# A change to a kernel

A Trainium2 kernel in Tile. Each change is traced through the code before it is run; then its result is given, and at the end why.

## The inputs

From the reference program:

~~~python
D_MODEL = 1024
BATCH = 1
SEQ = 256
DEPTH = 2
N_GROUPS = 4
GROUP_HEADS = 4
GROUP_WIDTH = D_MODEL // N_GROUPS
HEAD_DIM = GROUP_WIDTH // GROUP_HEADS
MIX_WIDTH = N_GROUPS * GROUP_WIDTH
CONV_WIDTH = 3
RWKV_DECAY_RANK = 64
RWKV_ICLR_RANK = 64
RWKV_GATE_RANK = 128
RWKV_GN_EPS = 64e-5
RET_CHUNK = 128
MLA_Q_RANK = 384
MLA_KV_RANK = 128
MLA_NOPE = 64
MLA_ROPE = 32
MLA_V = 64
ATTN_BLOCK = 128
D_FF = 2816
ROPE_BASE = 10000.0
NORM_EPS = 1e-6
MAX_POS_OFFSET = 4096
IN_SPLITS = (
    GROUP_WIDTH, GROUP_WIDTH, GROUP_WIDTH,
    GROUP_WIDTH, GROUP_WIDTH, GROUP_WIDTH,
    RWKV_DECAY_RANK, RWKV_DECAY_RANK,
    RWKV_ICLR_RANK, RWKV_ICLR_RANK,
    RWKV_GATE_RANK,
    GROUP_WIDTH, GROUP_WIDTH, GROUP_WIDTH, GROUP_WIDTH,
    MLA_Q_RANK, MLA_KV_RANK + MLA_ROPE,
)
IN_WIDTH = sum(IN_SPLITS)
N_MIXERS = 2
N_POOL_LAYERS = (DEPTH + 1) // 2
N_DN_LAYERS = DEPTH // 2
RMS_EPS = 1e-6
POOL_WINDOWS = (2, 4, 8, 16)
POOL_GROUPS = len(POOL_WINDOWS)
DN_CONV = 4
def setup_inputs(seed=0):
    out = dict(first_inputs(seed))
    for name, value in second_inputs(seed + 1).items():
        if name != "x":
            out[name + "_2"] = value
    return out
def setup_inputs(seed=0):
    import zlib
    import numpy as np
    out = dict(_drawn_inputs(seed))
    spreads = {}
    factors = {'rwkv_w2_f': 22.199,
     'rwkv_w2_b': 8.0,
     'rwkv_a2_b': 2.682,
     'rwkv_k_k': 87.629,
     'rwkv_lnx_b': 5.166,
     'ret_gn_g': 3.316,
     'mla_q_a_norm': 8.0,
     'mla_kv_a_norm': 4.969,
     'moe_router_b_2': 5.485,
     'rwkv_k_a': 2.718,
     'rwkv_lnx_g': 2.687}
    for name, (base, spread) in spreads.items():
        noise = np.random.default_rng([zlib.crc32(name.encode()), seed]).standard_normal(out[name].shape)
        drawn = base * np.exp(spread * noise) if base else spread * noise
        out[name] = __import__('jax').numpy.asarray(drawn.astype(out[name].dtype))
    for name, factor in factors.items():
        out[name] = (out[name] * factor).astype(out[name].dtype)
    return out
~~~

## The kernel

This version passes the check below. Parts that the changes do not touch are left out, as marked.

~~~python
from contextlib import ExitStack
import numpy as np
import concourse.bass as bass
import concourse.tile as tile
from concourse import mybir
F32 = mybir.dt.float32
F32R = mybir.dt.float32r
I32 = mybir.dt.int32
BF16 = mybir.dt.bfloat16
AF = mybir.ActivationFunctionType
OP = mybir.AluOpType
AX = mybir.AxisListType
PSUM = bass.MemoryType.PSUM
P = 128
S = 256
D = 1024
DT = D // P
FFT = 2816 // P
NE = 8
# ... lines 20 to 32 left out
        n += w
    return n
NPV = _pv_layout()
WAVE, FST, FB, FC = 0.8, 0.25, 1.2, 1.2
HA, HB = 100, 200
PRJ, OTH, GRP = (2, 3, 0), (2, 3, 0), ((2,), (3, 0))
LAT = 0.6, 0.6
GP = ('EX', 'B0', 'R1')
DQ = 1
EPT, RPT = ("wA", "SK1"), ("wA", "wA")
# ... lines 43 to 49 stand in the diff
    n = 0
    def add(name, a):
        nonlocal n
        a = np.asarray(a, np.float64)
        assert a.shape[0] == P
        _CC[name] = (n, a.shape[1])
        n += a.shape[1]
        cols.append(a)
    i = np.arange(P)
    add("ident", np.eye(P))
# ... lines 60 to 62 left out
    sel = np.zeros((P, P))
    for r in range(32):
        for off in (0, 32, 64, 96):
            sel[r, off + r] = 1.0
            sel[32 + r, off + r] = 1.0
    add("sel", sel)
    lv = []
    for b in range(7):
        w = 1 << b
        t, s = i[:, None], i[None, :]
        m = (t // (2 * w) == s // (2 * w)) & (t % (2 * w) >= w) & (s % (2 * w) < w)
        lv += [np.eye(P) - m, np.eye(P) - m.T]
# ... lines 75 to 81 stand in the diff
    inv_m = (10000.0 ** (-np.arange(half_m) / half_m)).astype(np.float32)
    rp = np.zeros((P, 12))
    for p in range(P):
        rp[p, 0:3] = (inv_r[p % 32], 0.25, 1.0)
        rp[p, 3:6] = (inv_r[p % 32], 0.0, -1.0 if p % 64 < 32 else 1.0)
        j = p % 16
        if p < 64:
            rp[p, 6:9] = (0.0, 0.25, 1.0)
        elif p < 96:
            rp[p, 6:9] = (inv_m[j], 0.25, 1.0)
# ... lines 92 to 95 left out
        elif p < 64:
# ... lines 97 to 105 left out
    for gi, w in enumerate((2, 4, 8, 16)):
# ... lines 107 to 122 left out
def _padcols(w, n):
    return np.concatenate([w, np.zeros((w.shape[0], n - w.shape[1]), w.dtype)], 1)
_DN_ORDER = [(p, g) for p in "kvz" for g in range(2)]
def _pack_ffn(g, u, d):
    gu = np.stack([_tiles(g), _tiles(u)], 1).reshape(-1, P, P)
    return np.concatenate([_chunks(gu), _chunks(_tiles(d).reshape(-1, P, P))], 0)
def _pack(inp):
    f = {k: np.asarray(v) for k, v in inp.items()}
    out = {}
    out["x"] = np.ascontiguousarray(f["x"][0].T.reshape(DT, P, S).transpose(1, 0, 2))
# ... lines 133 to 138 left out
    for l in range(2):
# ... lines 140 to 144 left out
        rest = {2: sec[11:15], 3: [sec[15], sec[16][:, :128], _padcols(np.concatenate([kr, krs], 1), P)], 0: sec[0:3]}
        order = sec[6:11] + [sec[4], sec[3], sec[5]] + [w for m in PRJ for w in rest[m]]
        win.append(_chunks(_tiles(np.concatenate(order, 1)).reshape(-1, P, P)))
        t = _tiles(f["w_out"][l])
        wout.append(np.concatenate([_chunks(t[:, [2 * m + p for m in g for p in range(2)]].reshape(-1, P, P)) for g in GRP + ((1,),)], 0))
# ... lines 150 to 168 left out
    pg = f["pool_w_group_2"][0]
# ... lines 170 to 175 left out
    order = [t for p, g in _DN_ORDER for t in parts[p](g)]
# ... lines 177 to 201 left out
class _K:
    def __init__(self, tc, A, out):
        self.tc, self.nc, self.A, self.out = tc, tc.nc, A, out
        self.uid = 0
        self.last_mm = {}
    def T(self, pool, shape, tag, dt=F32):
        self.uid += 1
        return pool.tile(shape, dt, name=f"{tag}_{self.uid}", tag=tag)
    def v(self, key):
        return self.nc.gpsimd if key in GP else self.nc.vector
    def mm(self, tile_, out, lhsT, rhs, start, stop):
        ins = self.nc.tensor.matmul(out, lhsT=lhsT, rhs=rhs, start=start, stop=stop)
        key = id(tile_)
        prev = self.last_mm.get(key)
        if start and prev is not None and prev[0] is tile_:
            self.tc.add_manual_dep(
                ins.ins, prev[1].ins.name,
                mybir.DependencyInfo(mybir.DependencyClass.NoSync, mybir.DependencyReason.DATA),
                reason="one open group in a bank")
        self.last_mm[key] = (tile_, ins)
        return ins
    def mm3(self, tile_, out, w, x, start, stop):
        (wh, wl), (xh, xl) = w, x
# ... lines 225 to 227 left out
    def tr(self, out, in_):
        self.nc.tensor.transpose(out, in_, self.c("ident"))
    def c(self, name):
        n, w = _CC[name]
        for lo, hi, t in self.cparts:
            if lo <= n and n + w <= hi:
                return t[:, n - lo:n - lo + w]
        raise KeyError(name)
# ... lines 236 to 238 left out
    def load_consts(self, pool, first, last, tag, eng=None, after=None):
# ... lines 240 to 251 left out
    def raw(self):
        if self.once:
            return self.T(self.once.pop(0), [P, 1024], "raw")
        self.nraw += 1
        return self.T(self.rawp[self.nraw % len(self.rawp)], [P, 1024], "raw")
    def load_half(self, ap, j, parts=1):
        if self.ahead:
            return self.ahead.pop(0)
        raw = self.raw()
        n = 1024 // parts
        for i in range(parts):
            self.nc.sync.dma_start(raw[:, i * n:i * n + n], ap[j, :, i * n:i * n + n])
        return raw
    def halves(self, raw, parts=1):
        nc = self.nc
        hi = self.T(self.hip, [P, 1024], "hi", F32R)
        lo = self.T(self.lop, [P, 1024], "lo", F32R)
        n = 1024 // parts
        for i in range(parts):
            c = slice(i * n, i * n + n)
            nc.scalar.activation(hi[:, c], raw[:, c], AF.Copy)
            nc.vector.tensor_tensor(lo[:, c], raw[:, c], hi[:, c].bitcast(F32), OP.subtract)
        return hi, lo
    def chunk(self, ap):
        raws, self.head = self.head or [self.load_half(ap, j) for j in range(2)], None
        return [self.halves(r) for r in raws]
    def stream(self, chunks):
        st = {"i": 0, "w": None}
# ... lines 280 to 288 left out
    def split(self, src, hi, lo, scale=None):
        nc = self.nc
        if scale is None:
            nc.scalar.activation(hi, src, AF.Copy)
            nc.vector.tensor_tensor(lo, src, hi.bitcast(F32), OP.subtract)
        else:
            nc.scalar.activation(hi, src, AF.Copy, scale=scale)
            nc.vector.scalar_tensor_tensor(lo, src, scale, hi.bitcast(F32), OP.mult, OP.subtract)
# ... lines 297 to 303 left out
            self.mm(tile_, dst[:, t * P:t * P + P], lhsT, self.c("ident"), True, True)
# ... lines 305 to 337 left out
    def ffn(self, w, gname, gi, half, extra=None):
        nc = self.nc
        XS, rs, rb = self.prep(gname, gi)
        with ExitStack() as st:
            hp = st.enter_context(self.tc.tile_pool(name=f"hp{self.uid}", bufs=1))
            ft = st.enter_context(self.tc.tile_pool(name=f"ft{self.uid}", bufs=2))
            nxt = self.stream([w[j] for j in range(33)])
            H = []
            for j in range(FFT):
# ... lines 347 to 353 left out
                sl = self.T(ft, [P, S], "sl")
# ... lines 355 to 371 left out
    def rope_tables(self, pool):
        nc = self.nc
        with self.tc.tile_pool(name="rope", bufs=1) as rp:
            pi = self.T(rp, [P, S], "pi", I32)
            nc.sync.dma_start(pi, self.A["pos"].partition_broadcast(P))
            pf = self.T(rp, [P, S], "pf")
# ... lines 378 to 403 left out
    def inverse(self, YP, lvl, Q):
# ... lines 405 to 410 left out
        for b in range(7):
            ps, p4 = bank(4)
# ... lines 413 to 425 left out
            else:
                j = int(b == 0)
                ps, p4 = bank(4)
# ... lines 429 to 459 left out
        for _ in self.weave(*gens):
            pass
    def proj_steps(self, nxt, XS, rb, n, dst, bank=None):
# ... lines 463 to 477 left out
        for _ in self.proj_steps(*args):
# ... lines 479 to 522 left out
    def rwkv(self, l, cols, R, K, V, WA, GD, lw, pool):
# ... lines 524 to 556 left out
        nc.scalar.activation(SF, SF, AF.Exp, scale=KAPPA)
# ... lines 558 to 571 left out
        ps = self.sbank()
        for p in range(2):
            self.mm(ps, b3(ps)[:, p, :], lw[:, 512 + p * P:512 + p * P + P], SGD, True, True)
        G = self.T(pool, [P, 2, S], "G")
# ... lines 576 to 582 left out
        SQ = self.T(pool, [P, 2, S], "SQ")
# ... lines 584 to 610 left out
        self.v('S').tensor_tensor(f4(KS), w4(KD, 0), w4(KD, 1), OP.add)
# ... lines 612 to 634 left out
        ps = self.sbank()
# ... lines 636 to 644 left out
        YF = self.T(pool, [P, 2, S], "YF")
        S0, RH, YP, Qs = {}, {}, {}, {}
        def chunk(d, wave):
            c = wave if d == 0 else 1 - wave
            return c, [d * 4 + p * 2 + c for p in range(2)]
        def score(d, wave, src, dst):
            _, ix = chunk(d, wave)
# ... lines 652 to 659 left out
        def values(d, wave):
            c, _ = chunk(d, wave)
# ... lines 662 to 670 left out
            elif d == 0:
                both = self.T(pool, [P, 2, S], "SQ")
                RH[0, 1], RH[1, 1] = both[:, 0, :], both[:, 1, :]
            nc.scalar.activation(RH[d, wave], ps[:, 0:S], AF.Copy, scale=-1.0)
            src, dst = ps[:, S:], YF[:, c, :]
# ... lines 676 to 680 left out
        def state(d):
            _, ix = chunk(d, 0)
            ps = self.sbank()
            p4 = ps.rearrange("p (a b) -> p a b", a=4)
# ... lines 685 to 698 left out
        def unit(d, wave):
# ... lines 700 to 714 left out
            U = us[wave][:, d, :]
# ... lines 716 to 737 left out
            src, dst = ps[:, 0:S], YF[:, c, :]
            nc.vector.tensor_tensor(dst, dst, src, OP.add)
        def first(d):
# ... lines 741 to 745 left out
        def rest():
# ... lines 747 to 760 left out
        for _ in waves():
            yield WAVE / FST
        y8 = YF.rearrange("p t (a b) -> p (t a) b", b=64)
        SQ = self.T(pool, [P, 8, 64], "SQ")
# ... lines 765 to 771 left out
        ps = self.sbank()
# ... lines 773 to 780 left out
    def retention(self, l, U, pool):
# ... lines 782 to 785 left out
        halves = []
# ... lines 787 to 792 left out
        for j in range(2):
            src, t = U[:, 2 * j:2 * j + 2, :], halves[j]
# ... lines 795 to 832 left out
        SQ = self.T(pool, [P, 2, S], "QA")
# ... lines 834 to 842 left out
    def mla(self, l, U, lw, pool):
# ... lines 844 to 846 left out
        _, rq = self.norm(self.sumsq([U[:, j, :] for j in range(3)]), 384, 1e-6)
        _, rk = self.norm(self.sumsq([U[:, 3, :]]), 128, 1e-6)
# ... lines 849 to 856 left out
        raws = [self.raw(), self.raw()]
# ... lines 858 to 862 left out
        ps = self.sbank()
# ... lines 864 to 867 left out
        scale = float(np.float32(96.0 ** -0.5))
        O = self.T(pool, [P, 2, S], "mO")
        ps = self.sbank()
# ... lines 871 to 874 left out
        for pr in range(2):
# ... lines 876 to 888 left out
            for hh in range(2):
# ... lines 890 to 908 left out
                p4 = ps.rearrange("p (a b) -> p a b", a=2)
# ... lines 910 to 935 left out
    def mix(self, l):
        nc, tc = self.nc, self.tc
        XS, rs, rb = self.prep("mix_norm", l * 8)
        with ExitStack() as st:
# ... lines 940 to 957 left out
            U = self.T(pool, [P, 9, S], "Ua")
# ... lines 959 to 1009 left out
    def pool_mix(self):
        nc, tc = self.nc, self.tc
        with ExitStack() as st:
# ... lines 1013 to 1018 left out
            for k in range(DT):
                hl = (self.T(self.xp, [P, S], f"xh{k}", F32R), self.T(self.xp, [P, S], f"xl{k}", F32R))
# ... lines 1021 to 1048 left out
            def window(gi, uT):
# ... lines 1050 to 1056 left out
                hl = (self.T(pool, [P, 2, S], f"pmh{gi}", F32R), self.T(pool, [P, 2, S], f"pml{gi}", F32R))
                self.split(ps.rearrange("p (a b) -> p a b", a=2), *hl)
                ms[gi] = hl
            for gi in range(4):
# ... lines 1061 to 1063 left out
                for k in range(DT):
                    c = slice(k % 4 * S, k % 4 * S + S)
                    wh, wl = (a[:, c] for a in w[k // 4])
# ... lines 1067 to 1086 left out
    def deltanet(self, outer):
# ... lines 1088 to 1093 left out
        with ExitStack() as st:
            pool = st.enter_context(tc.tile_pool(name="dn", bufs=1))
            p2 = st.enter_context(tc.tile_pool(name="dn2", bufs=2))
            p4 = st.enter_context(tc.tile_pool(name="dn4", bufs=3))
            first = st.enter_context(ExitStack())
            f1, f2, f3 = [first.enter_context(tc.tile_pool(name=f"df{n}", bufs=n, side="right")) for n in (1, 2, 3)]
# ... lines 1100 to 1105 left out
            EX, KQ, C, IR, EQ, YP, LQ, KN = {}, [], [], [], [], {}, {}, []
# ... lines 1107 to 1109 left out
            def gates():
                raw = self.T(pool, [P, P], "ba_raw")
# ... lines 1112 to 1126 left out
                    nc.tensor.transpose(ps[:, t * 16:t * 16 + 16], BF[:, t * P:t * P + P], self.c("ident")[0:16, 0:16])
# ... lines 1128 to 1168 left out
            def conv(cols, dst):
                raw = self.T(f3, [P, 2, S + 3], "cv")
# ... lines 1171 to 1223 left out
            def values(hg):
                for pr in (2 * hg, 2 * hg + 1):
# ... lines 1226 to 1232 left out
                    for hh in range(2):
                        for t in range(2):
                            nc.scalar.activation(VI[hg][:, o + hh, t, :], b4(ps)[:, hh * 2 + t, :], AF.Copy,
                                                 scale=IR[hg][:, t, o + hh:o + hh + 1])
# ... lines 1237 to 1243 left out
            def feed():
# ... lines 1245 to 1249 left out
                self.ringb = outer.enter_context(tc.tile_pool(name="rawb", bufs=NRB, side="right"))
# ... lines 1251 to 1334 left out
            ys, ahead = [None] * DT, []
# ... lines 1336 to 1366 left out
    def route(self, ys, pool, keep):
# ... lines 1368 to 1370 left out
        HH = self.T(keep, [P, 2, D], "HH", F32R)
        HL = self.T(keep, [P, 2, D], "HL", F32R)
        ACC = self.T(keep, [P, 2, D], "ACC")
# ... lines 1374 to 1377 left out
        low = self.T(pool, [P, NE, NE], "low")
        rev = self.c("rev8")
# ... lines 1380 to 1388 left out
        for n in range(DT):
# ... lines 1390 to 1394 left out
            nc.scalar.activation(sq, self.X[n], AF.Square)
            xg = self.T(pool, [P, S], f"hn{n % 4}")
            nc.scalar.activation(xg, self.X[n], AF.Copy, scale=self.pv("norm_ffn_g_2", 8 + n))
            if 0 < n < DT - 1:
                nc.vector.tensor_tensor(acc, acc, sq, OP.add)
            for t in range(2):
                self.mm(pl[t], pl[t][:, 0:NE], xg[:, t * P:t * P + P], rtw[:, n, :], n == 0, n == DT - 1)
            if n == DT - 1:
                for t in range(2):
                    for i, src in enumerate((acc, sq)):
                        self.mm(pn, pn[:, t:t + 1], src[:, t * P:t * P + P], self.c("ones")[:, 0:1], i == 0, i == 1)
# ... lines 1406 to 1408 left out
            if n % 4 == 3:
                o = slice((n // 4) * 512, (n // 4) * 512 + 512)
                for t in range(2):
                    self.split(pt[t], HH[:, t, o], HL[:, t, o])
        ms = self.T(pool, [P, 2], "ms")
        nc.vector.tensor_scalar(ms, pn[:, 0:2], 1.0 / D, 1e-6, OP.mult, OP.add)
        RS = self.T(keep, [P, 2], "RS")
        nc.gpsimd.tensor_tensor(RS, ms, self.mhalf[:, 0:2], OP.pow)
        lg = self.T(pool, [P, 2, NE], "lg")
        for t in range(2):
            nc.vector.scalar_tensor_tensor(lg[:, t, :], pl[t][:, 0:NE], RS[:, t:t + 1], self.prow[:, 16:24], OP.mult, OP.add)
        for half in range(2):
            pt = [self.sbank() for t in range(2)]
            for n in range(4):
                turn(self.X[half * 4 + n], pt, n)
            for t in range(2):
                nc.scalar.activation(ACC[:, t, half * 512:half * 512 + 512], pt[t], AF.Copy)
        def v(tag):
            return self.T(pool, [P, 2, NE], tag)
        cmp = self.T(pool, [P, 2, NE, NE], "cmp")
        tie = self.T(pool, [P, 2, NE, NE], "tie")
        other, own = [a.broadcast_to([P, 2, NE, NE]) for a in (lg[:, :, None, :], lg[:, :, :, None])]
        nc.vector.tensor_tensor(tie, other, own, OP.is_equal)
        nc.vector.tensor_tensor(cmp, other, own, OP.is_gt)
        nc.vector.tensor_tensor(tie, tie, low[:, None].broadcast_to([P, 2, NE, NE]), OP.mult)
        nc.vector.tensor_tensor(cmp, cmp, tie, OP.add)
        rank = self.T(pool, [P, 2, NE, 1], "rank")
        nc.vector.tensor_reduce(rank, cmp, AX.X, OP.add)
        rank = rank.rearrange("p t a b -> p t (a b)")
        sel = self.T(pool, [P, 2, NE], "sel", BF16)
        nc.vector.tensor_scalar(sel, rank, 2.0, None, OP.is_lt)
        ps = self.sbank()
# ... lines 1441 to 1443 left out
        key = self.T(keep, [P, 2, NE], "key")
        nc.vector.scalar_tensor_tensor(key, ps[:, 0:16].rearrange("p (a b) -> p a b", a=2), 1.0, sel, OP.add, OP.mult)
        pc = self.sbank()
        for t in range(2):
            self.mm(pc, pc[:, 0:8], onesb, sel[:, t, :], t == 0, t == 1)
        o1, l2 = v("o1"), v("l2")
        m = [self.T(pool, [P, 2, 1], f"m{r}") for r in range(2)]
        nc.vector.tensor_reduce(m[0], lg, AX.X, OP.max)
        nc.vector.tensor_scalar(o1, rank, 1.0, None, OP.is_lt)
        nc.vector.scalar_tensor_tensor(l2, o1, -3.0e38, lg, OP.mult, OP.add)
        nc.vector.tensor_reduce(m[1], l2, AX.X, OP.max)
        w2 = self.T(pool, [P, 2, 1], "w2")
        nc.vector.tensor_tensor(w2, m[1], m[0], OP.subtract)
        nc.scalar.activation(w2, w2, AF.Exp)
        w1 = self.T(pool, [P, 2, 1], "w1")
        nc.vector.tensor_scalar(w1, w2, 1.0, None, OP.add)
        nc.vector.reciprocal(w1, w1)
        nc.vector.tensor_tensor(w2, w2, w1, OP.mult)
        o2, GT = v("o2"), self.T(keep, [P, 2, NE], "GT")
        nc.vector.tensor_tensor(o2, sel, o1, OP.subtract)
# ... lines 1464 to 1485 stand in the diff
            key = kb
        def gather(es):
            w = len(es)
            OH = self.T(p1, [P, 2, 2, P], "OH", F32R)[:, :, 0:w, :]
# ... lines 1490 to 1496 stand in the diff
                for j in range(2 // w):
                    for i, src in enumerate((HH, HL)):
                        for t in range(2):
                            self.mm(ps, p4[:, i, j * w:j * w + w, :], src[:, t, (k + j) * P:(k + j) * P + P], OH[:, t],
                                    t == 0, t == 1)
                if w == 2:
                    nc.vector.tensor_copy(XG[0][:, :, k, :], p4[:, :, 0, :])
                    nc.scalar.activation(XG[1][:, :, k, :], p4[:, :, 1, :], AF.Copy)
                elif k % 4:
                    nc.scalar.activation(XG[0][:, :, k:k + 2, :], p4, AF.Copy)
                else:
                    nc.vector.tensor_copy(XG[0][:, :, k:k + 2, :], p4)
            out = []
            ps = self.T(self.psx, [P, 512], "x")
            for u in range(w):
                for t in range(2):
                    self.tr(ps[:, (u * 2 + t) * P:(u * 2 + t + 1) * P], OH[:, t, u, :].bitcast(F32))
            OT = self.T(pool, [P, 2, 2, P], "OT", F32R)
            nc.scalar.activation(OT[:, 0:w], ps[:, 0:w * 2 * P].rearrange("p (a b c) -> p a b c", a=w, b=2), AF.Copy)
            ps = self.T(self.psx, [P, 512], "x")
            for u in range(w):
                for t in range(2):
                    self.mm(ps, ps[:, u:u + 1], OH[:, t, u, :].bitcast(F32), RS[:, t:t + 1], t == 0, t == 1)
            RX = self.T(pool, [P, 2], "RX")
            nc.vector.tensor_copy(RX[:, 0:w], ps[:, 0:w])
            return [(XG[u], OT[:, u], RX[:, u:u + 1]) for u in range(w)]
        def gate_up(e, fb, XG, RX):
            gu = []
            for m in range(2):
                ps = self.T(self.psg, [P, 512], "gu")
                for q in range(2):
                    ch = self.chunk(self.A["moe"][e][fb * 6 + m * 2 + q])
                    for kk in range(4):
                        k = q * 4 + kk
                        wh, wl = ch[kk // 2]
                        c = slice((kk % 2) * 512, (kk % 2) * 512 + 512)
                        xh, xl = XG[:, 0, k, :], XG[:, 1, k, :]
                        self.mm(ps, ps, xh, wh[:, c], k == 0, False)
                        self.mm(ps, ps, xl, wh[:, c], False, False)
                        self.mm(ps, ps, xh, wl[:, c], False, k == DT - 1)
                gu.append(ps)
            sl = self.T(pool, [P, 512], "sl")
            nc.scalar.activation(sl, gu[0], AF.Silu, scale=RX)
            nc.vector.scalar_tensor_tensor(sl, gu[1], RX, sl, OP.mult, OP.mult)
            return sl
        def down(e, fb, sl, ya, OT):
            ps = self.T(self.psx, [P, 512], "x")
            for i in range(4):
                self.tr(ps[:, i * P:i * P + P], sl[:, i * P:i * P + P])
            hh = self.T(p1, [P, 4, P], "hh", F32R)
            hl = self.T(p1, [P, 4, P], "hl", F32R)
            self.split(ps.rearrange("p (a b) -> p a b", a=4), hh, hl)
            end = (e, fb) == (NE - 1, 6)
            if end:
                raws = [self.load_half(self.A["moe"][e][fb * 6 + 4 + j // 2], j % 2, 2) for j in range(4)]
                self.gb, self.fin = self.raw(), self.raw()
                nc.sync.dma_start(self.gb, self.A["prow"][:, 24:24 + D].partition_broadcast(P))
            for n in range(2):
                if not end:
                    ch = self.chunk(self.A["moe"][e][fb * 6 + 4 + n])
                for i in range(4):
                    c = slice((i % 2) * 512, (i % 2) * 512 + 512)
                    first, last = fb == 0 and i == 0, fb == 6 and i == 3
                    if end and i % 2 == 0:
                        w = self.halves(raws[2 * n + i // 2], 2)
                    wh, wl = w if end else ch[i // 2]
                    self.mm(ya[n], ya[n], hh[:, i, :], wh[:, c], first, False)
                    self.mm(ya[n], ya[n], hl[:, i, :], wh[:, c], False, False)
                    self.mm(ya[n], ya[n], hh[:, i, :], wl[:, c], False, last)
            if fb == 6:
# ... lines 1567 to 1574 stand in the diff
                ps = self.T(self.psx, [P, 512], "x")
                self.mm(ps, ps, OT[:, t, :], yh, True, False)
                self.mm(ps, ps, OT[:, t, :], yl, False, True)
                nc.vector.scalar_tensor_tensor(ACC[:, t, c], ps, GT[:, t, e:e + 1], ACC[:, t, c], OP.mult, OP.add)
# ... lines 1579 to 1616 stand in the diff
    def final(self, ACC):
        nc = self.nc
        cs = [slice(n * 512, n * 512 + 512) for n in range(2)]
        O = [self.raw() for t in range(2)]
        f = self.fin
        nc.vector.tensor_tensor(O[1][:, cs[0]], ACC[:, 1, cs[0]], self.gb[:, cs[0]], OP.mult)
        nc.vector.scalar_tensor_tensor(f[:, 4:6], f[:, 0:2], 1e-6, f[:, 2:4], OP.add, OP.add)
        nc.gpsimd.tensor_tensor(f[:, 6:8], f[:, 4:6], self.mhalf[:, 0:2], OP.pow)
        nc.vector.tensor_tensor(O[1][:, cs[1]], ACC[:, 1, cs[1]], self.gb[:, cs[1]], OP.mult)
        for c in cs:
            nc.vector.scalar_tensor_tensor(O[0][:, c], ACC[:, 0, c], f[:, 6:7], self.gb[:, c], OP.mult, OP.mult)
            nc.scalar.activation(O[1][:, c], O[1][:, c], AF.Copy, scale=f[:, 7:8])
        for c in cs:
            for t in range(2):
                nc.sync.dma_start(self.out[t * P:t * P + P, c], O[t][:, c])
    def build(self):
        nc, tc = self.nc, self.tc
        with ExitStack() as st:
            def pool(n, b, to=st, **k):
                return to.enter_context(tc.tile_pool(name=n, bufs=b, **k))
            cst = pool("cst", 1)
            stx = st.enter_context(ExitStack())
            self.tp = pool("tp", 2, stx)
            self.xp = pool("xp", 1, stx)
            ring = pool("raw", 4, side="right")
            self.nraw, self.rawp, self.once, self.ahead = -1, [ring], [], []
            self.hip = pool("hi", 3, side="right")
            self.lop = pool("lo", 3, side="right")
# ... lines 1645 to 1647 left out
            XA = self.T(self.xp, [P, DT, S], "x")
            self.X = [XA[:, k, :] for k in range(DT)]
            nc.sync.dma_start(self.pvt, self.A["pv"])
            first = self.A["ffn"][0][0]
            self.head = [self.load_half(first, 0)]
            for q in range(2):
                nc.sync.dma_start(XA[:, 4 * q:4 * q + 4, :], self.A["x"][:, 4 * q:4 * q + 4, :])
            self.head.append(self.load_half(first, 1))
            self.load_consts(cst, "ident", "ones", "c_id", nc.sync)
            self.identr = self.T(cst, [P, P], "identr", F32R)
            nc.scalar.activation(self.identr, self.c("ident"), AF.Copy)
# ... lines 1659 to 1661 left out
            with ExitStack() as st1:
                self.psm = pool("psm", 2, st1, space=PSUM)
                stc = st1.enter_context(ExitStack())
                cmix = pool("cmix", 1, stc)
                self.imask = self.T(cmix, [P, 512], "imask", I32)
                def extra(j, after):
                    if j == 2:
                        self.load_consts(cmix, "rope", "ret3", "c_ret", nc.sync, after)
                        self.load_consts(cmix, "blk2", "sel", "c_mix", nc.sync, after)
                        for t, a in ((self.lvlt, "lvl"), (self.imask, "imask")):
                            nc.vector.tensor_copy(t[0:1, 0:1], after[0:1, 0:1])
                            nc.sync.dma_start(t, self.A[a])
                    if j == 8:
                        self.rope_tables(cmix)
                for l in range(2):
                    self.seg(self.ffn, self.A["ffn"][2 * l], "ffn1_norm", 8 * l, True, None if l else extra, s=2, m=4)
                    self.seg(self.mix, l, s=NS, t=NT)
                    self.seg(self.ffn, self.A["ffn"][2 * l + 1], "ffn2_norm", 8 * l, True, s=2, m=4)
                stc.close()
                self.cparts = self.cparts[:1]
                cst2 = pool("cst2", 1, side="right")
                self.load_consts(cst2, "tri", "dmask", "c_dn")
                self.prow = self.T(cst2, [P, 24], "prow")
                nc.gpsimd.dma_start(self.prow, self.A["prow"][:, 0:24].partition_broadcast(P))
                self.seg(self.pool_mix, s=2, m=4)
                self.seg(self.ffn, self.A["ffn"][4], "norm_ffn_g_2", 0, False, s=2, m=4)
                ys, ahead = self.seg(self.deltanet, st, s=2, u=3, c=1)
# ... lines 1689 to 1703 stand in the diff
            self.moe(*r)
def kernel(**inputs):
    import concourse.bacc as bacc
    from concourse.bass_utils import run_bass_kernel_spmd
    nc = bacc.Bacc("TRN2", target_bir_lowering=False, num_devices=1)
    arrays, args = {}, {}
    for name, a in _pack(inputs).items():
        arrays[f"in_{name}"] = a
        args[name] = nc.dram_tensor(f"in_{name}", a.shape, mybir.dt.from_np(a.dtype), kind="ExternalInput").ap()
    out = nc.dram_tensor("out_0", (S, D), F32, kind="ExternalOutput").ap()
# ... lines 1714 to 1716 left out
    return r.results[0]["out_0"].reshape(1, S, D)
~~~

## The check

Each version is built for the chip and then run in the instruction-level simulator with its race detector on. The run must end, and the outputs must be finite and agree with the reference within bounds. A version can fail by a data race, a semaphore race, a deadlock, NaN or inf, wrong values, a read of memory that it has not written, or a refusal by the build. The simulator fills memory that was never written with NaN and refuses most reads of bytes that still belong to an earlier tile. Tile gives a tile its slot at its first write; tiles of one tag take their slots in the order in which the code first writes them, while other ready work may be reordered; a deadlock over slots is found when the kernel is built. The race detector takes semaphore waits and drains, with what follows from them, as order. Queue order serves between TensorE's matmuls and transposes, except in the row-tile case below; on another engine it does not order a compute instruction's write after an earlier compute instruction's read, whatever the distance. It also counts as data races, when nothing orders them, two engines on one PSUM bank and 32-partition quadrant, reads included; two matmuls from different row tiles of one tiling mode into one bank and quadrant; and two Pool instructions in which different Q7 cores both read or both write the same 16 partitions, the cores being counted from each operand's start partition. A wait on an engine's compute instruction covers its earlier compute instructions. Most reads of SBUF or PSUM bytes last written under another tensor's name are refused, padding included.

## Change 1, to the kernel above

~~~diff
--- before.py
+++ after.py
@@ -43,7 +43,9 @@
 HS, HU = 200, 100
 DNW, DNC = 0.3, 0.5
 NS, NT = 4, 2
-NRB, NRC, NRD, NRE, NRF = 8, 12, 4, 3, 2
+NRB, NRC, NRE = 8, 12, 3
+PLACES = (0, 3, 4, 1, 5, 6, 2, 7)
+FEW = [r not in (1, 2) for r in PLACES]
 _CC = {}
 def _const_arrays():
     cols = []
@@ -75,7 +77,9 @@
     add("tri", i[:, None] <= i[None, :])
     add("tris", i[:, None] < i[None, :])
     add("iota", np.broadcast_to(i[None, :] + 1, (P, P)))
+    add("zero", np.zeros((P, P)))
     add("rev8", np.broadcast_to(8.0 - np.arange(8)[None, :], (P, 8)))
+    add("places", np.broadcast_to(np.array(PLACES, float)[None, :], (P, 8)))
     add("dmask", np.where(i[:, None] <= i[None, :], 0.0, -1.0e30))
     half_r, half_m = 32, 16
     inv_r = (10000.0 ** (-np.arange(half_r) / half_r)).astype(np.float32)
@@ -1464,22 +1468,54 @@
         nc.vector.tensor_tensor(GT, o2, w2.broadcast_to([P, 2, NE]), OP.mult)
         nc.vector.tensor_tensor(o1, o1, w1.broadcast_to([P, 2, NE]), OP.mult)
         nc.vector.tensor_tensor(GT, GT, o1, OP.add)
-        cm = self.T(keep, [P, 1], "cm")
-        nc.vector.tensor_reduce(cm, pc[:, 0:8], AX.X, OP.max)
-        ci = self.T(keep, [P, 1], "ci", I32)
-        nc.vector.tensor_copy(ci, cm)
-        return HH, HL, ACC, RS, GT, key, ci
+        cnt = self.T(pool, [P, NE], "cnt")
+        nc.vector.tensor_copy(cnt, pc[:, 0:8])
+        many = self.T(pool, [P, NE], "many")
+        nc.vector.tensor_scalar(many, cnt, 64.5, None, OP.is_gt)
+        cv = self.T(pool, [P, 4], "cv")
+        nc.vector.tensor_reduce(cv[:, 0:1], cnt, AX.X, OP.max)
+        nc.vector.tensor_reduce(cv[:, 2:3], many, AX.X, OP.add)
+        nc.vector.scalar_tensor_tensor(cv[:, 2:3], many[:, 0:1], 8.0, cv[:, 2:3], OP.mult, OP.add)
+        nc.vector.tensor_scalar(cv[:, 3:4], cv[:, 0:1], P + 0.5, None, OP.is_lt)
+        nc.vector.scalar_tensor_tensor(cv[:, 1:2], cv[:, 2:3], 2.5, cv[:, 3:4], OP.is_lt, OP.mult)
+        ci = self.T(keep, [P, 2 + NE], "ci", I32)
+        nc.vector.tensor_copy(ci[:, 0:2], cv[:, 0:2])
+        nc.vector.tensor_scalar(cnt[:, 0:1], cnt[:, 0:1], 2.0 * S, None, OP.add)
+        other, own = [a.broadcast_to([P, NE, NE]) for a in (cnt[:, None, :], cnt[:, :, None])]
+        more, same = [self.T(pool, [P, NE, NE], n) for n in ("more", "same")]
+        nc.vector.tensor_tensor(same, other, own, OP.is_equal)
+        nc.vector.tensor_tensor(more, other, own, OP.is_gt)
+        nc.vector.tensor_tensor(same, same, low, OP.mult)
+        nc.vector.tensor_tensor(more, more, same, OP.add)
+        crank = self.T(pool, [P, NE], "crank")
+        nc.vector.tensor_reduce(crank, more, AX.X, OP.add)
+        at = self.T(pool, [P, NE, NE], "at")
+        nc.vector.tensor_tensor(at, crank[:, None, :].broadcast_to([P, NE, NE]),
+                                self.c("places")[:, :, None].broadcast_to([P, NE, NE]), OP.is_equal)
+        nc.vector.tensor_tensor(more, at, rev[:, None, :].broadcast_to([P, NE, NE]), OP.mult)
+        nc.vector.tensor_reduce(cnt, more, AX.X, OP.add)
+        nc.vector.tensor_scalar(ci[:, 2:], cnt, -1.0, 8.0, OP.mult, OP.add)
+        def placed(src, name):
+            prod = self.T(pool, [P, 2, NE, NE], "placed")
+            nc.vector.tensor_tensor(prod, at[:, None].broadcast_to([P, 2, NE, NE]),
+                                    src[:, :, None, :].broadcast_to([P, 2, NE, NE]), OP.mult)
+            dst = self.T(keep, [P, 2, NE, 1], name)
+            nc.vector.tensor_reduce(dst, prod, AX.X, OP.add)
+            return dst.rearrange("p t a b -> p t (a b)")
+        keyp = placed(key, "keyp")
+        keyl = self.T(keep, [P, 2, NE], "keyl")
+        nc.vector.tensor_scalar(keyl, keyp, 0.5, 64.0, OP.is_gt, OP.mult)
+        nc.vector.tensor_tensor(keyl, keyl, keyp, OP.add)
+        GTp = placed(GT, "GTp")
+        BOTH = self.T(keep, [P, 2, 64], "BOTH")
+        for i in range(2):
+            nc.vector.tensor_tensor(BOTH[:, i, :], self.c("ident")[:, 0:64], self.c("ident")[:, 64:128], OP.add)
+        return HH, HL, ACC, RS, GT, key, ci, (keyp, keyl, GTp, BOTH.rearrange("p a b -> p (a b)"))
     def experts(self, base, HH, HL, ACC, RS, GT, key, st):
         nc, tc = self.nc, self.tc
         def open_(name, bufs):
             return st.enter_context(tc.tile_pool(name=f"{name}{base}", bufs=bufs))
-        pool, p1, px = open_("moe", 2), open_("moe1", 1), [open_("moex", 1)]
-        late = []
-        rooms = [0, 1, 2, 0, 1, 2, 0, 1]
-        if not base:
-            early = st.enter_context(ExitStack())
-            ringf = early.enter_context(tc.tile_pool(name="rawf", bufs=NRF))
-            self.once += [ringf] * NRF
+        pool, p1, px, py = open_("moe", 2), open_("moe1", 1), open_("moex", 1), open_("moey", 1)
         if base:
             kb = self.T(pool, [P, 2, NE], "kb")
             nc.vector.tensor_scalar(kb, key, float(base), None, OP.subtract)
@@ -1490,7 +1526,7 @@
             for t in range(2):
                 for u, e in enumerate(es):
                     nc.vector.tensor_scalar(OH[:, t, u, :], self.c("iota"), key[:, t, e:e + 1], None, OP.is_equal)
-            XG = [self.T(px[rooms.pop(0)], [P, 2, DT, P], "XG", F32R) for e in es]
+            XG = [self.T(px, [P, 2, DT, P], "XG", F32R) for e in es]
             for k in range(0, DT, 2 // w):
                 ps = self.T(self.psx, [P, 512], "x")
                 p4 = ps.rearrange("p (i j c) -> p i j c", i=2, j=2)
@@ -1567,8 +1603,8 @@
                 for n in range(2):
                     scatter(e, n, ya[n], OT, end)
         def scatter(e, n, y, OT, end):
-            yh = self.T(late[0], [P, 512], f"yh{n}", F32R)
-            yl = self.T(late[0], [P, 512], f"yl{n}", F32R)
+            yh = self.T(py, [P, 512], f"yh{n}", F32R)
+            yl = self.T(py, [P, 512], f"yl{n}", F32R)
             self.split(y, yh, yl)
             c = slice(n * 512, n * 512 + 512)
             for t in range(2):
@@ -1579,38 +1615,183 @@
                 if end:
                     self.squares(ACC, t, n)
         steps = [(e, fb) for e in range(NE) for fb in range(7)]
-        G = gather([0])
         ya, pend = None, None
         for e, fb in steps + [(None, None)]:
             if e is not None:
-                if (e, fb) == (0, 5):
-                    self.early.close()
-                    if not base:
-                        early.close()
-                    px += [open_("moex2", 1), open_("moex3", 1)]
-                    late.append(open_("moey", 1))
+                if fb == 0:
+                    g, = gather([e])
+                sl = gate_up(e, fb, g[0], g[2])
+            if pend is not None:
+                pe, pf, psl, pg = pend
+                if pf == 0:
+                    ya = [self.T(self.psy, [P, 512], f"y{n}") for n in range(2)]
+                down(pe, pf, psl, ya, pg)
+            pend = (e, fb, sl, g[1]) if e is not None else None
+    def short(self, HH, HL, ACC, RS, keyp, keyl, GTp, BOTH, where, st):
+        nc, tc = self.nc, self.tc
+        def open_(name, bufs):
+            return st.enter_context(tc.tile_pool(name=name, bufs=bufs))
+        pool, p1, px, py = open_("few", 2), open_("few1", 1), open_("fewx", 1), open_("fewy", 1)
+        rooms = [0, 1, 2, 0, 1, 2, 0, 1]
+        def gather(es):
+            w = len(es)
+            OH, OL = [self.T(p1, [P, 2, 2, P], n, F32R)[:, :, 0:w, :] for n in ("OH", "OL")]
+            for t in range(2):
+                for u, e in enumerate(es):
+                    nc.vector.tensor_scalar(OH[:, t, u, :], self.c("iota"), keyp[:, t, e:e + 1], None, OP.is_equal)
+                    nc.vector.tensor_scalar(OL[:, t, u, :], self.c("iota") if FEW[e] else self.c("zero"),
+                                            keyl[:, t, e:e + 1] if FEW[e] else 1.0, None, OP.is_equal)
+            XG = [self.T(px, [P, 1 if FEW[e] else 2, DT, P], f"XG{rooms[e]}", F32R) for e in es]
+            many = [u for u in range(w) if not FEW[es[u]]]
+            nk = 4 // w if not many else 1
+            yield
+            for k in range(0, DT, nk):
+                ps = self.T(self.psx, [P, 512], "x")
+                for j in range(nk):
+                    o = ps[:, j * w * P:(j + 1) * w * P]
+                    c = slice((k + j) * P, (k + j) * P + P)
+                    for i, (src, one) in enumerate(((HH, OH), (HL, OL))):
+                        for t in range(2):
+                            self.mm(ps, o, src[:, t, c], one[:, t].rearrange("p a b -> p (a b)"), i + t == 0, i + t == 2)
+                for u in many:
+                    for t in range(2):
+                        self.mm(ps, ps[:, 2 * P:3 * P], HL[:, t, k * P:k * P + P], OH[:, t, u, :], t == 0, t == 1)
+                    nc.scalar.activation(XG[u][:, 1, k, :], ps[:, 2 * P:3 * P], AF.Copy)
+                p4 = ps[:, 0:nk * w * P].rearrange("p (j u c) -> p j u c", j=nk, u=w)
+                for u in range(w):
+                    if (k // nk + u) % 2:
+                        nc.scalar.activation(XG[u][:, 0, k:k + nk, :], p4[:, :, u, :], AF.Copy)
+                    else:
+                        nc.vector.tensor_copy(XG[u][:, 0, k:k + nk, :], p4[:, :, u, :])
+                yield
+            OB = self.T(p1, [P, 2, 2, P], "OB")[:, :, 0:w, :]
+            nc.vector.tensor_tensor(OB, OH.bitcast(F32), OL.bitcast(F32), OP.add)
+            ps = self.T(self.psx, [P, 512], "x")
+            for u in range(w):
+                for t in range(2):
+                    self.tr(ps[:, (u * 2 + t) * P:(u * 2 + t + 1) * P], OB[:, t, u, :])
+            OT = self.T(pool, [P, 2, 2, P], "OT", F32R)
+            nc.scalar.activation(OT[:, 0:w], ps[:, 0:w * 2 * P].rearrange("p (a b c) -> p a b c", a=w, b=2), AF.Copy)
+            yield
+            ps = self.T(self.psx, [P, 512], "x")
+            for u in range(w):
+                for t in range(2):
+                    self.mm(ps, ps[:, u:u + 1], OB[:, t, u, :], RS[:, t:t + 1], t == 0, t == 1)
+            RX = self.T(pool, [P, 2], "RX")
+            nc.vector.tensor_copy(RX[:, 0:w], ps[:, 0:w])
+            G.extend((XG[u], OT[:, u], RX[:, u:u + 1]) for u in range(w))
+        def gate_up(e, fb, XG, RX):
+            gu = []
+            for m in range(2):
+                ps = self.T(self.psg, [P, 512], "gu")
+                for q in range(2):
+                    ch = self.chunk(where(e)[fb * 6 + m * 2 + q])
+                    for kk in range(4):
+                        k = q * 4 + kk
+                        wh, wl = ch[kk // 2]
+                        c = slice((kk % 2) * 512, (kk % 2) * 512 + 512)
+                        self.mm(ps, ps, XG[:, 0, k, :], wh[:, c], k == 0, False)
+                        if not FEW[e]:
+                            self.mm(ps, ps, XG[:, 1, k, :], wh[:, c], False, False)
+                        self.mm(ps, ps, XG[:, 0, k, :], wl[:, c], False, k == DT - 1)
+                gu.append(ps)
+                if m == 0 and FEW[e]:
+                    both = self.T(pool, [P, 512], "both")
+                    nc.scalar.activation(both, ps, AF.Copy)
+            if FEW[e]:
+                self.mm(gu[0], gu[0], BOTH, both, True, True)
+            sl = self.T(pool, [P, 512], "sl")
+            nc.scalar.activation(sl, gu[0], AF.Silu, scale=RX)
+            nc.vector.scalar_tensor_tensor(sl, gu[1], RX, sl, OP.mult, OP.mult)
+            return sl
+        def down(e, fb, sl, ya, OT):
+            ps = self.T(self.psx, [P, 512], "x")
+            p4 = ps.rearrange("p (a b) -> p a b", a=4)
+            hh = self.T(p1, [P, 4, P], "hh", F32R)
+            if FEW[e]:
+                n = slice(0, 64)
+                for i in range(4):
+                    self.mm(ps, p4[:, i, n], sl[:, i * P:i * P + P], BOTH[:, n], True, True)
+                self.split(p4[:, :, n], hh[:, :, n], hh[:, :, 64:])
+            else:
+                for i in range(4):
+                    self.tr(p4[:, i, :], sl[:, i * P:i * P + P])
+                hl = self.T(p1, [P, 4, P], "hl", F32R)
+                self.split(p4, hh, hl)
+            end = (e, fb) == (NE - 1, 6)
+            if end:
+                raws = [self.load_half(where(e)[fb * 6 + 4 + j // 2], j % 2, 2) for j in range(4)]
+                self.gb, self.fin = self.raw(), self.raw()
+                nc.sync.dma_start(self.gb, self.A["prow"][:, 24:24 + D].partition_broadcast(P))
+            for n in range(2):
+                if not end:
+                    ch = self.chunk(where(e)[fb * 6 + 4 + n])
+                for i in range(4):
+                    c = slice((i % 2) * 512, (i % 2) * 512 + 512)
+                    first, last = fb == 0 and i == 0, fb == 6 and i == 3
+                    if end and i % 2 == 0:
+                        w = self.halves(raws[2 * n + i // 2], 2)
+                    wh, wl = w if end else ch[i // 2]
+                    self.mm(ya[n], ya[n], hh[:, i, :], wh[:, c], first, False)
+                    if not FEW[e]:
+                        self.mm(ya[n], ya[n], hl[:, i, :], wh[:, c], False, False)
+                    self.mm(ya[n], ya[n], hh[:, i, :], wl[:, c], False, last)
+            if fb == 6:
+                for n in range(2):
+                    scatter(e, n, ya[n], OT, end)
+        def scatter(e, n, y, OT, end):
+            yh = self.T(py, [P, 512], f"yh{n}", F32R)
+            yl = self.T(py, [P, 512], f"yl{n}", F32R)
+            self.split(y, yh, yl)
+            c = slice(n * 512, n * 512 + 512)
+            for t in range(2):
+                ps = self.T(self.psx, [P, 512], "x")
+                self.mm(ps, ps, OT[:, t, :], yh, True, False)
+                self.mm(ps, ps, OT[:, t, :], yl, False, True)
+                nc.vector.scalar_tensor_tensor(ACC[:, t, c], ps, GTp[:, t, e:e + 1], ACC[:, t, c], OP.mult, OP.add)
+                if end:
+                    self.squares(ACC, t, n)
+        steps = [(e, fb) for e in range(NE) for fb in range(7)]
+        G = []
+        for _ in gather([0]):
+            pass
+        ya, pend = None, None
+        for e, fb in steps + [(None, None)]:
+            if e is not None:
                 sl = gate_up(e, fb, G[e][0], G[e][2])
             if pend is not None:
                 pe, pf, psl, pg = pend
                 if pf == 0:
                     ya = [self.T(self.psy, [P, 512], f"y{n}") for n in range(2)]
-                down(pe, pf, psl, ya, pg[1])
-                if pf == 4 and pe == 0:
-                    G += gather([1])
-                elif pf == 4 and pe % 2 and pe < NE - 1:
-                    G += gather([pe + 1, pe + 2])
-            cur = G[e] if e is not None else None
-            pend = (e, fb, sl, cur) if e is not None else None
-    def moe(self, HH, HL, ACC, RS, GT, key, ci):
+                down(pe, pf, psl, ya, pg)
+                es = [1] if pe == 0 else [pe + 1, pe + 2] if pe % 2 and pe < NE - 1 else None
+                if pf == 4 and es:
+                    for _ in gather(es):
+                        pass
+            pend = (e, fb, sl, G[e][1]) if e is not None else None
+    def moe(self, HH, HL, ACC, RS, GT, key, ci, few):
         nc, tc = self.nc, self.tc
         most = nc.values_load(ci[0:1, 0:1], min_val=0, max_val=S)
+        ok = nc.values_load(ci[0:1, 1:2], min_val=0, max_val=1)
+        sp = mybir.EngineType.SP
+        order = [nc.values_load(ci[0:1, 2 + e:3 + e], engines=(sp,), min_val=0, max_val=NE - 1) for e in range(1, NE)]
+        moe, ahead = self.A["moe"], self.ahead
+        def where(e):
+            return moe[bass.ds(order[e - 1], 1)][0] if e else moe[0]
+        with tc.If(ok > 0) as way:
+            self.ahead = list(ahead)
+            with ExitStack() as st:
+                self.short(HH, HL, ACC, RS, *few, where, st)
+                self.final(ACC)
         def run(base):
             with ExitStack() as st:
                 self.experts(base, HH, HL, ACC, RS, GT, key, st)
                 self.final(ACC)
-        run(0)
-        with tc.If(most > P):
-            run(P)
+        with way.Else():
+            self.ahead = list(ahead)
+            run(0)
+            with tc.If(most > P):
+                run(P)
     def squares(self, ACC, t, n):
         self.nc.scalar.activation(self.fin[:, 512:], ACC[:, t, n * 512:n * 512 + 512], AF.Square,
                                   scale=D ** -0.5, accum_out=self.fin[:, 2 * n + t:2 * n + t + 1])
@@ -1689,15 +1870,14 @@
                 keep = pool("keep", 1, side="right")
                 ringb = self.ringb
                 ringc = pool("rawc", NRC, side="right")
-                self.early = st.enter_context(ExitStack())
-                ringd = pool("rawd", NRD, self.early, side="right")
-                rest = [ringc] * NRC + [ringd] * NRD
                 with tc.tile_pool(name="route", bufs=1) as rp:
                     r = self.seg(self.route, ys, rp, keep)
                 stx.close()
             ringe = pool("rawe", NRE)
-            self.nraw, self.rawp = -1, [ringb] * NRB + [ringc] * NRC + [ring] * 4 + [ringe] * NRE
-            self.once, self.ahead = rest + [ring] * 4 + [ringe] * NRE, ahead
+            self.once, self.nraw = [], NRB - 1
+            self.rawp = [ringb] * NRB + [ringc] * NRC + [ring] * 4 + [ringe] * NRE
+            ahead += [self.load_half(self.A["moe"][0][j // 2], j % 2) for j in range(NRB, len(self.rawp))]
+            self.ahead = ahead
             self.psx = pool("psx", 2, space=PSUM)
             self.psy = pool("psy", 1, space=PSUM)
             self.psg = pool("psg", 4, space=PSUM)
~~~

### Trace

1. Hunks in order.
- Constants: NRD and NRF go; `PLACES` and `FEW` arrive.
- `_const_arrays`: "zero" (128 columns) and "places" (8) are added between "iota" and "dmask".
- `route`: `cm` goes. `ci` becomes [P,10] I32; `cnt`, `many`, `cv`, `crank`, `at`, `keyp`, `keyl`, `GTp`, `BOTH` arrive.
- `experts`: pools reduced to `moe`, `moe1`, `moex`, `moey`; gather runs at each expert's start.
- `short`: a new path with 64-slot experts, tags OH, OL, XG0..2, OB, OT, RX, both, sl, hh, hl, yh, yl.
- `moe`: If/Else on `ok`, seven SP registers, `self.ahead` restored for each branch.
- `build`: `rawd` goes, `once` is emptied, `nraw = NRB - 1`, and 19 more half loads are appended to `ahead`.

2. Constants. Both additions lie inside the span of `load_consts(cst2, "tri", "dmask", "c_dn")`, so `self.c("zero")` and `self.c("places")` resolve in a pool that lives to the end. Growth is 136*4 = 544 bytes per partition.

3. Are the new `route` numbers right? `many` marks counts above 64.5. `cv[2] = 8*many[0] + sum`; a large expert 0 gives at least 9, which fails `2.5 ... OP.is_lt`. Two other large experts give 2, which passes. `cv[:, 3:4]` requires a maximum of at most 128. Adding 512 to `cnt[:, 0:1]` gives expert 0 rank 0. The tie term `same * low` has the same own/other layout as the passing rank code. `at[place, expert]` is 1 where the rank equals `PLACES[place]`; the sum of `at * rev` is 8 - expert, and `*-1 + 8` gives the expert. Place 0 is expert 0. The large ranks 1 and 2 sit at places 3 and 6, exactly where `FEW` is false. All of `ci` is written before `values_load`, whose last column is 9. This closes.

4. Does `short` gather correctly? An unselected key is 0; `keyl` stays 0 and never matches iota, which starts at 1. With at most 64 tokens OH fills columns 0..63 and OL columns 64..127. The accumulation HH@OH + HL@OL opens at `i + t == 0` and stops at `i + t == 2`, four matmuls. For w=1, nk=4 and 4*128 = 512 columns are used. For [4,5], nk=2 and 2*256 = 512. For [2,3] and [6,7], nk=1 uses 0..255, and the large expert's second group uses 256..383. Each group closes before the next opens; by the Trainium skill's PSUM page `first_mm` clears bits and not data, so the completed columns survive.

5. Is the fold complete, given that only `m == 0` makes `both`? `BOTH[k, m]` is 1 when k and m agree modulo 64, so `self.mm(gu[0], gu[0], BOTH, both, True, True)` gives every row the whole gate. `gu[1]` stays in parts, but `silu(g)*u_hi + silu(g)*u_lo` is linear in u, and `BOTH[:, n]` in `down` adds the rows. `hh` is written in full: columns 0..63 high, 64..127 low. `ya` then holds two partial row sets, and OT, the transpose of OH + OL, sends both to the token. RX covers both row sets. The PSUM columns 64..127 of `p4[:, i]` are neither written nor read there. Closed.

6. Slots in `short`. XG0 serves places 0, 3, 6; XG1 serves 1, 4, 7; XG2 serves 2, 5. The gather at (3,4) takes XG1 and XG2 while place 3 holds XG0; the one at (5,4) takes XG0 and XG1, both finished. OT with two slots holds places 0 and 1, then [2,3] in the first slot after scatter(0). PSUM is 2 + 2 + 4 = 8 banks. No cycle appears among these tags.

7. The raw rings. `self.once, self.nraw = [], NRB - 1` starts at 7, and `rawp` has 8+12+4+3 = 27 entries. Loads j = 8..26 advance `nraw` to 26, one per remaining slot. With the 8 halves that `NRB - 1` implies came from `deltanet` (its lines are left out), `ahead` has 27 tiles.

8. Does the order of `ahead` match the order of use? The new loads are `self.load_half(self.A["moe"][0][j // 2], j % 2)`: j = 8, 9 bring chunk 4; 10, 11 chunk 5; 12, 13 chunk 6; ...; 26 brings chunk 13, half 0. The consumer is `if self.ahead: return self.ahead.pop(0)`, which ignores its `ap` and `j`, so position alone decides.
Iteration (0,0) runs `gate_up` with chunks 0..3, positions 0..7, which match. `pend` is None, so no `down` runs. Iteration (0,1) runs `gate_up` first, asking for `fb * 6 + m * 2 + q` = 6, 7, 8, 9 at positions 8..15. It receives chunks 4, 5, 6, 7. Only then does `down(0, 0)` ask for chunks 4 and 5 at positions 16..19, and it receives 8 and 9.
Iteration (0,2) asks for 12..15 at positions 20..27. It receives 10, 11, 12 and 13 half 0, and then, with the list empty, a correct load of chunk 15 half 1.

9. Could another line reorder this? `where(0)` returns `moe[0]`, but its result is discarded while `ahead` is nonempty. In the Else branch `experts` has the same gate_up-before-down loop and the same list copy, so it errs identically. Shapes are all [P,1024] and every tile is written, so nothing here is refused or NaN. The first gate chunk of block 1 is multiplied by down-projection weights, and block 0's down step uses gate/up weights.

10. How large is the error? Expert 0's blocks 0, 1 and 2 of 7 are affected. Every token routed to expert 0 receives unrelated products weighted by its gate. That is an error of the order of a large share of the expert's contribution, not a rounding difference.

11. The If itself. The first branch refills ring slots while the Else branch, traced later, still reads the same 27 `ahead` tiles. Position 27 in the If body takes a `ringb` slot whose tile has readers in Else. If a release waits for all accessors, including those of the other branch, the build could find a slot deadlock. How the builder releases tiles across exclusive branches is not shown by the printed lines, so this stays a possibility.

12. Remaining accesses. Weight loads go through `nc.sync`, which is where the `order` registers live. PSUM operands appear on no Pool instruction in the new code, and each new Vector instruction has at most one PSUM tensor input. A full SBUF sum cannot be formed from the printed lines.

13. Ranking. The mismatch of step 8 is certain on every schedule and in both branches: finite values far from the reference. The slot cycle of step 11 would come earlier, at build time, but rests on builder behaviour that is not established. The forecast is wrong values, with a build-time deadlock as the main alternative.

Verdict before the run: it gives wrong values (chance of passing: 4 in 100).

### Result

The version deadlocked.

~~~text
DeadlockException: Deadlock detected!
Tile raw_3472_20145 (needed by I-20146, InstDMACopy from kernel.py::267) is waiting for a slot of tag 'raw' of pool 'rawb' (bufs=8); all of that tag's slots are held by raw_3245_19111, raw_3246_19113, raw_3247_19115, raw_3248_19117, raw_3249_19119, raw_3250_19121, raw_3251_19123, raw_3252_19125.
Tile raw_3500_20238 (needed by I-20239, InstDMACopy from kernel.py::267) is waiting for a slot of tag 'raw' of pool 'rawc' (bufs=12); all of that tag's slots are held by raw_3376_19694, raw_3377_19696, raw_3378_19698, raw_3379_19700, raw_3380_19702, raw_3381_19704, raw_3382_19706, raw_3383_19708, raw_3384_19710, raw_3385_19712, raw_3386_19714, raw_3387_19716.
Tile raw_3542_20374 (needed by I-20375, InstDMACopy from kernel.py::267) is waiting for a slot of tag 'raw' of pool 'raw' (bufs=4); all of that tag's slots are held by raw_3388_19718, raw_3389_19720, raw_3390_19722, raw_3391_19724.
Tile raw_3556_20417 (needed by I-20418, InstDMACopy from kernel.py::267) is waiting for a slot of tag 'raw' of pool 'rawe' (bufs=3); all of that tag's slots are held by raw_3392_19726, raw_3393_19728, raw_3394_19730.
Tile OH_3932_21656 (needed by I-21658, InstTensorScalarPtr from kernel.py::1641) is waiting for a slot of tag 'OH' of pool 'few1' (bufs=1); all of that tag's slots are held by OH_3618_20623.
Tile OL_3933_21657 (needed by I-21659, InstTensorScalarPtr from kernel.py::1642) is waiting for a slot of tag 'OL' of pool 'few1' (bufs=1); all of that tag's slots are held by OL_3619_20624.
If the tiles on a line above must be live at the same time, raise bufs= for their tag or give some of them another tag.
  line 1894, in kernel: with tile.TileContext(nc, schedule_with_timeline_sim=True) as tc:
~~~

## Trying a fix

Step 11 found it: waiting raw_3472 is the position 27 load, and raw_3245 to raw_3252 (rawb) and raw_3376 to raw_3394 (rawc, raw, rawe) are the 27 `ahead` tiles. OH and OL likely wait downstream. Prefetched tiles need slots outside the rotation; step 8's misordered loads must go too.

~~~diff
--- before.py
+++ after.py
@@ -1875,7 +1875,6 @@
                 stx.close()
             ringe = pool("rawe", NRE)
-            self.once, self.nraw = [], NRB - 1
-            self.rawp = [ringb] * NRB + [ringc] * NRC + [ring] * 4 + [ringe] * NRE
-            ahead += [self.load_half(self.A["moe"][0][j // 2], j % 2) for j in range(NRB, len(self.rawp))]
+            self.once, self.nraw = [], -1
+            self.rawp = [ringc] * NRC + [ring] * 4 + [ringe] * NRE
             self.ahead = ahead
             self.psx = pool("psx", 2, space=PSUM)
~~~

The eight `rawb` tiles may stay live through both branches, since no later load asks for their slots. They hold chunks 0 to 3, which the first `gate_up` wants, so step 8's mismatch also goes. The other 19 slots rotate among tiles born inside a branch; the tail needs about eight live. The remaining risk is a second fault in the branches or the register-addressed loads, which the deadlock hid. Chance of passing: 77 in 100.

The patched version passed the check.

The run confirms that keeping `rawb` out of the rotation and dropping the 19 loads ends the deadlock and leaves correct values. It was not run on a chip. The patch cures the fault for the check and keeps both branches. It gives up the 19 extra prefetches and eight rotating slots. That `rawb` holds chunks 0 to 3 was inferred from left-out lines. Neither half of the patch was tested alone.

## Why change 1 failed

A tile's release depends on all its accessors, and Tile schedules an If as one unit. Here every tile of `ahead` is loaded before the If and read inside it, by `halves` in `short` and in `experts`, so it stays held while the If body asks for the same slots. Before the change `run(0)` stood outside any If and consumed `ahead` once, so `run(P)` found the list empty and shared no prefetched tile.

On a chip. The build stops while the instructions are being ordered, so no program exists and nothing reaches a chip.

The trace in hindsight. Step 11 found the cycle and then let it go: "How the builder releases tiles across exclusive branches is not shown by the printed lines, so this stays a possibility." With Tile's release rule, both copies of `ahead` and the 27-slot count of step 7, the case was settled. Step 13 then ranked a run-time fault above a build-time one, although only a finished build can give values.

The mismatch in step 8 recounts correctly: `gate_up(0, 1)` asks for chunks 6 to 9 and pops 4 to 7. It never showed in a run, since the failing build stopped first. The patched version does not have it, because its build code no longer appends chunks 4 to 13 and each later load is made when asked for.

To carry over. When a change hands tiles loaded before a conditional to its branches, count those tiles as holders of their slots through the whole conditional. If the first branch needs more slots of those tiles' pool at one time than such holders leave free, the build deadlocks.
